# A change to a kernel

A Trainium2 kernel in raw Bass. Each change is traced through the code before it is run; then its result is given, and at the end why.

## The inputs

From the reference program:

~~~python
D_MODEL = 1024
BATCH = 1
SEQ = 256
DEPTH = 1
HEAD_DIM = 64
DSWA_PATTERNS = ((128, 1), (512, 4), (2048, 16))
DSWA_HEADS_PER_GROUP = 4
DSWA_GROUPS = len(DSWA_PATTERNS)
DSWA_HEADS = DSWA_GROUPS * DSWA_HEADS_PER_GROUP
FOX_HEADS = 8
ATTN_BLOCK = 128
NUM_BUCKETS = 32
MAX_DISTANCE = 2048
N_EXPERTS = 32
TOP_K = 4
D_FF_EXPERT = D_MODEL
SWIGLU_LIMIT = 7.0
SWIGLU_ALPHA = 1.702
EXPERT_BLOCK = 256
RMS_EPS = 1e-6
NEG_INF = -1e30
DSWA_WIDTH = DSWA_HEADS * HEAD_DIM
DSWA_OUT_WIDTH = DSWA_HEADS_PER_GROUP * HEAD_DIM
FOX_WIDTH = FOX_HEADS * HEAD_DIM
IN_PROJ_WIDTH = 3 * DSWA_WIDTH + 3 * FOX_WIDTH + FOX_HEADS + 2 * D_MODEL
kernel_name = "hybrid_dilated_fox_moe_layer"
_drawn_inputs = setup_inputs
def setup_inputs(seed: int = 0) -> dict:
    key = jax.random.key(seed)
    ks = jax.random.split(key, 20)
    f32 = jnp.float32
    nrm = lambda k, shape, s: jax.random.normal(k, shape, f32) * s
    return {
        "x": nrm(ks[0], (BATCH, SEQ, D_MODEL), 1.0),
        "ln1_g": 1.0 + nrm(ks[1], (DEPTH, D_MODEL), 0.02),
        "w_in": nrm(ks[2], (DEPTH, D_MODEL, IN_PROJ_WIDTH), D_MODEL ** -0.5),
        "b_forget": jnp.linspace(1.0, 6.0, FOX_HEADS, dtype=f32)[None, :] + nrm(ks[3], (DEPTH, FOX_HEADS), 0.1),
        "b_gate": nrm(ks[4], (DEPTH, 2 * D_MODEL), 0.1),
        "q_norm_a": 1.0 + nrm(ks[5], (DEPTH, HEAD_DIM), 0.02),
        "k_norm_a": 1.0 + nrm(ks[6], (DEPTH, HEAD_DIM), 0.02),
        "q_norm_b": 1.0 + nrm(ks[7], (DEPTH, HEAD_DIM), 0.02),
        "k_norm_b": 1.0 + nrm(ks[8], (DEPTH, HEAD_DIM), 0.02),
        "rel_bias": nrm(ks[9], (NUM_BUCKETS, DSWA_HEADS), 0.5),
        "w_branch_a": nrm(ks[10], (DEPTH, DSWA_OUT_WIDTH, D_MODEL), DSWA_OUT_WIDTH ** -0.5),
        "w_branch_b": nrm(ks[11], (DEPTH, FOX_WIDTH, D_MODEL), FOX_WIDTH ** -0.5),
        "w_out": nrm(ks[12], (DEPTH, D_MODEL, D_MODEL), D_MODEL ** -0.5),
        "ln2_g": 1.0 + nrm(ks[13], (DEPTH, D_MODEL), 0.02),
        "w_router": nrm(ks[14], (DEPTH, D_MODEL, N_EXPERTS), D_MODEL ** -0.5),
        "b_router": nrm(ks[15], (DEPTH, N_EXPERTS), 0.01),
        "w_gate_up": nrm(ks[16], (DEPTH, N_EXPERTS, D_MODEL, 2 * D_FF_EXPERT), D_MODEL ** -0.5),
        "b_gate_up": nrm(ks[17], (DEPTH, N_EXPERTS, 2 * D_FF_EXPERT), 0.01),
        "w_down": nrm(ks[18], (DEPTH, N_EXPERTS, D_FF_EXPERT, D_MODEL), D_FF_EXPERT ** -0.5),
        "b_down": nrm(ks[19], (DEPTH, N_EXPERTS, D_MODEL), 0.01),
    }
def setup_inputs(seed=0):
    import zlib
    import numpy as np
    out = dict(_drawn_inputs(seed))
    spreads = {}
    factors = {'ln1_g': 2.784,
     'b_gate': 2.881,
     'q_norm_a': 6.904,
     'k_norm_a': 4.896,
     'q_norm_b': 7.674,
     'k_norm_b': 3.592,
     'b_gate_up': 23.79,
     'b_down': 27.471,
     'ln2_g': 2.683,
     'b_router': 4.064}
    for name, (base, spread) in spreads.items():
        noise = np.random.default_rng([zlib.crc32(name.encode()), seed]).standard_normal(out[name].shape)
        drawn = base * np.exp(spread * noise) if base else spread * noise
        out[name] = __import__('jax').numpy.asarray(drawn.astype(out[name].dtype))
    for name, factor in factors.items():
        out[name] = (out[name] * factor).astype(out[name].dtype)
    return out
~~~

## The kernel

This version passes the check below. Parts that the changes do not touch are left out, as marked.

~~~python
from contextlib import ExitStack
import numpy as np
import concourse.bass as bass
from concourse import mybir
F32 = mybir.dt.float32
I32 = mybir.dt.int32
U32 = mybir.dt.uint32
ALU = mybir.AluOpType
ACT = mybir.ActivationFunctionType
AX_X = mybir.AxisListType.X
P = 128
D = 1024
SEQ = 256
TT = SEQ // P
KB = D // P
HD = 64
GROUPS, SLOTHEADS = 3, 4
AH = GROUPS * SLOTHEADS
AW = AH * HD
FH = 8
FW = FH * HD
EPS = 1e-6
NEG = -1e30
NB = 32
NE = 32
TOPK = 4
LIMIT, ALPHA = 7.0, 1.702
SLOTS = 64
MAXPASS = SEQ // SLOTS
BIG = 10000.0
RING = 6
EXTRA = 3
SLOT = 4096
BANK = 512
QKW = 2 * AW + 2 * FW
VW = AW + FW
IN_CHUNKS = [
# ... lines 38 to 49 left out
]
NQK = 6
NIN = len(IN_CHUNKS)
NSMALL = 12
GATE0 = 8
QK_BATCHES = [(0, 4, 0), (4, 2, 0), (6, 4, 1), (10, 2, 1), (12, 4, 2), (16, 4, 3)]
FLIP_AT = 2
TOEP = 2 * P + P
PAIRS = ([("a", t, s) for t in range(TT) for s in (0, 2)]
         + [("b", t, s) for t in range(TT) for s in (0, 2, 4, 6)])
NPAIR = len(PAIRS)
NPA = 2 * TT
NU = 2 * NPAIR
NUA = 2 * NPA
def keys(p):
    return (PAIRS[p][1] + 1) * P
def width(p):
    return keys(p) * (GROUPS if PAIRS[p][0] == "a" else 1)
def blocks(p):
    kind, t, _ = PAIRS[p]
    return [(i, g, k) for i in range(2) for g in range(GROUPS if kind == "a" else 1) for k in range(t + 1)]
PIECES = [(p, blocks(p)[n:n + 4]) for p in range(NPAIR) for n in range(0, len(blocks(p)), 4)]
NGATE = TT * (NIN - GATE0)
def attention_order():
    order, filled = [], 0
    def fill(count):
        nonlocal filled
        for _ in range(min(count, NGATE * KB - filled)):
            order.append(("fill", filled))
            filled += 1
# ... lines 80 to 96 left out
ATTENTION = attention_order()
def build(nc, a, out):
    with ExitStack() as ctx:
        def sb(name, shape, dt=F32):
            return ctx.enter_context(nc.sbuf_tensor(name, shape, dt))
        def sem(name):
            return ctx.enter_context(nc.semaphore(name))
        ring = [sb(f"ring{i}", [P, SLOT]) for i in range(RING)]
        ps = [ctx.enter_context(nc.psum_tensor(f"ps{i}", [P, 2 * BANK], F32)) for i in range(4)]
        def bank(i):
            return ps[i // 2][:, (i % 2) * BANK:(i % 2 + 1) * BANK]
        xres = sb("xres", [P, TT, D])
# ... lines 109 to 114 left out
        reg_r = sb("reg_r", [P, AH * SEQ])
# ... lines 116 to 119 left out
        merged = h
# ... lines 121 to 123 left out
        hn = h
        hT = reg_t[:, :].rearrange("p (k s) -> p k s", k=KB)
# ... lines 126 to 131 left out
        bdown = reg_r[:, 2 * D:3 * D]
# ... lines 133 to 137 left out
        rel = reg_b[0:NB, 3 * TOEP:3 * TOEP + AH]
        vflat = vals[:, :, :].rearrange("p t d -> p (t d)")
        hw = TT * TOPK * NE
        hit = vflat[:, 0:hw].rearrange("p (t k e) -> p t k e", t=TT, k=TOPK)
        ghit = vflat[:, hw:2 * hw].rearrange("p (t k e) -> p t k e", t=TT, k=TOPK)
        GT = vflat[0:NE, 2 * hw:2 * hw + SEQ]
        logits, mask, G, posm = (vflat[:, 3 * hw + i * TT * NE:3 * hw + (i + 1) * TT * NE]
                                 .rearrange("p (t e) -> p t e", t=TT) for i in range(4))
        at = [0]
        def take(n):
            at[0] += n
            assert at[0] <= TT * QKW
            return reg_a[:, at[0] - n:at[0]]
# ... lines 151 to 161 left out
        table = reg_b[:, SLOT + 264:SLOT + 264 + 5 * (MAXPASS * NE + 1)].rearrange("p (e c) -> p e c", c=5)
        zeros = h[:, 0, 0:SEQ]
        ident = sb("ident", [P, P])
# ... lines 165 to 174 left out
        thr = sb("thr", [P, MAXPASS - 1])
        g1 = sb("g1", [P, KB])
        g2 = sb("g2", [P, KB])
        gain = sb("gain", [P, 4])
        fbias = sb("fbias", [P, FH])
        rbias = sb("rbias", [P, NE])
        wr = sb("wr", [P, KB, NE])
        stat = sb("stat", [P, 4, TT])
        qstat = sb("qstat", [P, 2, TT, QKW // HD])
        fz = sb("fz", [P, TT, FH])
        fw = sb("fw", [P, 3, TT, FH])
        logf = sb("logf", [P, TT, FH])
# ... lines 187 to 200 left out
        over = sb("over", [P, MAXPASS - 1])
        more = sb("more", [P, 1])
        counts = sb("counts", [P, 3], I32)
        scratch = nc.dram_tensor("rel_rows", [AH * TOEP], F32, kind="Internal")
# ... lines 205 to 207 left out
        gbias_in, ebias_in, x2_in = sem("gbias_in"), sem("ebias_in"), sem("x2_in")
# ... lines 209 to 221 left out
        oT_ps, oT_act, oT_dve, br_ps, br_mul, merged_ok = (sem(n) for n in (
            "oT_ps", "oT_act", "oT_dve", "br_ps", "br_mul", "merged_ok"))
        mT_ps, mT_ok, wo_ps, x1_ok = (sem(n) for n in ("mT_ps", "mT_ok", "wo_ps", "x1_ok"))
        sq2, var2, std2, rstd2, hn_ok, h2_ps, h2_ok = (sem(n) for n in (
            "sq2", "var2", "std2", "rstd2", "hn_ok", "h2_ps", "h2_ok"))
        lg_ps, lg_ok, tops, topm, gexp2, rt, mask_ok = (sem(n) for n in (
            "lg_ps", "lg_ok", "tops", "topm", "gexp2", "rt", "mask_ok"))
        pos_ps, GT_ps, GT_ok, tab_ok, cnt_ok = (sem(n) for n in ("pos_ps", "GT_ps", "GT_ok", "tab_ok", "cnt_ok"))
        zero_ok = sem("zero_ok")
        col_ok, pick_ok, gpick_ok, xg_ps, xg_ok, gp_ps, gp_ok = (sem(n) for n in (
            "col_ok", "pick_ok", "gpick_ok", "xg_ps", "xg_ok", "gp_ps", "gp_ok"))
        gu_ps, g_ok, sig_ok, u_ok, ug_ok, mid_ok, midT_ps, midT_ok = (sem(n) for n in (
# ... lines 234 to 240 left out
        def landing(n):
            s = n % RING
            return 16 * (n // RING + 1) + (16 if s in extra and n >= extra[s] else 0)
        pre_land = [max([landing(n) for n in range(n_pre) if n % RING == s]) for s in range(RING)] + [0] * EXTRA
        PER = 6
        def eslot(c, odd):
            return RING + c if odd and c < EXTRA else (n_pre + c) % RING
        w_in = a["w_in"][0]
        def expert_load(eng, e, c, odd):
            slot, done = slots[eslot(c, odd)], landed[eslot(c, odd)]
            if c < 4:
                j, kh = c // 2, c % 2
                src = a["w_gate_up"][0][bass.ds(e, 1)].rearrange(
                    "o (p k) (w j c) -> p (o k) w j c", k=KB, w=2, j=2)[:, kh * 4:kh * 4 + 4, :, j, :]
                dst = slot.rearrange("p (k w c) -> p k w c", k=4, w=2)
                for w in range(2):
                    eng.dma_start(dst[:, :, w, :], src[:, :, w, :]).then_inc(done, 16)
            else:
                kh = c - 4
                src = a["w_down"][0][bass.ds(e, 1)].rearrange("o (k p) c -> p (o k) c", p=P)[:, kh * 4:kh * 4 + 4, :]
                eng.dma_start(slot.rearrange("p (k c) -> p k c", k=4), src).then_inc(done, 16)
        def eland(c):
            return 32 if c < 4 else 16
        block = ctx.enter_context(nc.Block())
        @block.sync
        def _(sp):
# ... lines 267 to 273 left out
            def in_chunk_read(n):
                if n < GATE0:
                    sp.wait_ge(proj, 2 * (n + 1))
                else:
                    sp.wait_ge(gate_ps, TT * (n - GATE0 + 1))
# ... lines 279 to 301 left out
            def load_first(t, e, odd):
                sp.wait_ge(used, t * 3 - 5)
                expert_load(sp, e, 0, odd)
                sp.wait_ge(gu_ps, t * 2 - 3)
                expert_load(sp, e, 1, odd)
                sp.wait_ge(used, t * 3 - 4)
                expert_load(sp, e, 2, odd)
            def load_last(t, e):
                sp.wait_ge(gu_ps, t * 2)
                expert_load(sp, e, 3, False)
                sp.wait_ge(used, t * 3)
                expert_load(sp, e, 4, False)
                sp.wait_ge(dn_ps, t)
                expert_load(sp, e, 5, False)
            with sp.Fori(0, (NE - 2) // 2) as i:
                for u in range(2):
                    load_first(i * 2 + (u + 2), i * 2 + (u + 2), u == 1)
                    load_last(i * 2 + (u + 1), i * 2 + (u + 1))
            load_last(NE - 1, NE - 1)
            sp.wait_ge(cnt_ok, 4)
            passes = sp.value_load(counts[0:1, 1:2], min_val=1, max_val=MAXPASS)
            with sp.If(passes > 1):
# ... lines 324 to 337 left out
        def _(pool):
# ... lines 339 to 367 left out
            for i in range(NGATE):
                pool.wait_ge(gate_raw, i + 1)
                o = (i // TT) * BANK
                g = gates[:, i % TT, o:o + BANK]
                pool.tensor_tensor(g, g, gate_bias[:, o:o + BANK], ALU.add).then_inc(gate_z, 1)
            pool.wait_ge(tab_ok, 1)
            pool.wait_ge(cnt_ok, 4)
            pairs = pool.value_load(counts[0:1, 2:3], min_val=NE // 2, max_val=MAXPASS * NE // 2)
            def select(t, odd, first):
                pool.tensor_copy(cols, table[:, bass.ds(t, 1), :].rearrange("p o c -> p (o c)")).then_inc(col_ok, 1)
                pool.wait_ge(col_ok, t + 1)
                if not first:
                    pool.wait_ge(xg_ps, t)
                    pool.wait_ge(gp_ps, t)
                pool.tensor_tensor(sel_e[:, odd, :], ones[:, 0:SLOTS], cols[:, 4:5].to_broadcast([P, SLOTS]), ALU.mult)
                for tt in range(TT):
                    last = pool.tensor_scalar(pick[:, tt, :], slot_no[:, 0:SLOTS], cols[:, tt:tt + 1], None,
                                              ALU.is_equal)
                last.then_inc(pick_ok, 1)
                for tt in range(TT):
                    last = pool.tensor_scalar(gpick[:, tt, :], slot_no[:, :], cols[:, tt:tt + 1],
                                              cols[:, 2 + tt:3 + tt], ALU.is_equal, ALU.mult)
                last.then_inc(gpick_ok, 1)
            select(0, 0, True)
            with pool.Fori(0, pairs) as i:
                for u in range(2):
                    pool.wait_ge(gpick_ok, i * 2 + (u + 1))
                    select(i * 2 + (u + 1), 1 - u, False)
        @block.scalar
        def _(act):
# ... lines 398 to 400 left out
            small = [
                (fbias[:, :], a["b_forget"][0:1, :].to_broadcast([P, FH])),
                (g2[:, :], a["ln2_g"][0].rearrange("(p k) -> p k", k=KB)),
                (rbias[:, :], a["b_router"][0:1, :].to_broadcast([P, NE])),
                (wr[:, :, :], a["w_router"][0].rearrange("(p k) e -> p k e", k=KB)),
            ]
            for i, n in enumerate(("q_norm_a", "k_norm_a", "q_norm_b", "k_norm_b")):
                for half in range(2):
                    small.append((gain[half * HD:(half + 1) * HD, i:i + 1], a[n].rearrange("o d -> d o")))
            assert len(small) == NSMALL
            for t in range(TT):
                act.wait_ge(x_in, 16 * TT)
                if t:
                    act.wait_ge(sq1, t)
                act.activation(hT[:, 0:4, :].rearrange("p k s -> p (k s)"), xres[:, t, :], ACT.Square,
                               accum_out=stat[:, 0, t:t + 1]).then_inc(sq1, 1)
            act.wait_ge(var1, 1)
            act.activation(stat[:, 2, :], stat[:, 1, :], ACT.Sqrt).then_inc(std1, 1)
# ... lines 419 to 468 left out
            act.wait_ge(oT_ps, 1)
            act.activation(oT[:, :, 0:P], ps[0][:, 0:6 * P].rearrange("p (k s) -> p k s", k=6), ACT.Copy).then_inc(oT_act, 1)
            for t in range(TT):
                act.wait_ge(mT_ps, t + 1)
                act.activation(mT[:, :, t * P:(t + 1) * P], ps[t][:, :].rearrange("p (k s) -> p k s", k=KB),
                               ACT.Copy).then_inc(mT_ok, 1)
            for t in range(TT):
                act.wait_ge(x1_ok, 2 * (t + 1))
                act.activation(merged[:, t, :], xres[:, t, :], ACT.Square, accum_out=stat[:, 0, t:t + 1]).then_inc(sq2, 1)
            act.wait_ge(var2, 1)
            act.activation(stat[:, 2, :], stat[:, 1, :], ACT.Sqrt).then_inc(std2, 1)
            act.wait_ge(topm, 1)
            for t in range(TT):
                act.activation(egate[:, t, :], top[:, t, 0:TOPK], ACT.Exp, bias=ntop[:, t:t + 1],
                               accum_out=esum[:, t:t + 1]).then_inc(gexp2, 1)
            act.wait_ge(GT_ps, 1)
            act.activation(GT, bank(5)[0:NE, 0:SEQ], ACT.Copy).then_inc(GT_ok, 1)
            act.wait_ge(cnt_ok, 4)
            steps = act.value_load(counts[0:1, 0:1], min_val=NE, max_val=MAXPASS * NE)
            act.wait_ge(gp_ps, 1)
            act.activation(gpickT, bank(7)[:, 0:TT * P], ACT.Copy).then_inc(gp_ok, 1)
            with act.Fori(0, steps) as t:
                for j in range(2):
                    act.wait_ge(g_ok, 2 * t + j + 1)
                    act.activation(glu_s, glu_g, ACT.Sigmoid, scale=ALPHA).then_inc(sig_ok, 1)
# ... lines 494 to 506 left out
        def _(dve):
# ... lines 508 to 516 left out
            for i in range(4):
                t, half = i // 2, i % 2
                dve.wait_ge(hT_ps, i + 1)
                dve.tensor_tensor(hT[:, 4 * half:4 * half + 4, t * P:(t + 1) * P],
                                  bank(i).rearrange("p (k s) -> p k s", k=4),
                                  g1[:, 4 * half:4 * half + 4].unsqueeze(2).to_broadcast([P, 4, P]),
                                  ALU.mult).then_inc(hT_ok, 1)
            dve.wait_ge(rel_ps, 1)
            dve.tensor_tensor(rrow, bank(4)[0:AH, 0:TOEP], rmask, ALU.add).then_inc(rel_ok, 1)
            dve.wait_ge(small_in, 16 * NSMALL)
            for i in (0, 2):
                dve.tensor_scalar(gain[:, i:i + 1], gain[:, i:i + 1], HD ** -0.5, None, ALU.mult).then_inc(gain_ok, 1)
            for c in range(GATE0):
                dve.wait_ge(proj, 2 * c + 2)
# ... lines 531 to 575 left out
            def attn_out(n, u0, u1, src, dst):
                dve.wait_ge(pr_ok, u1)
                dve.reciprocal(rden[:, u0:u1], den[:, u0:u1]).then_inc(rden_ok, 1)
                dve.wait_ge(rden_ok, n)
                dve.wait_ge(pv, 1 + max(i for i, (p, _) in enumerate(PIECES) if 2 * p < u1))
                dve.tensor_tensor(dst.rearrange("p (u d) -> p u d", d=HD), src.rearrange("p (u d) -> p u d", d=HD),
                                  rden[:, u0:u1].unsqueeze(2).to_broadcast([P, u1 - u0, HD]), ALU.mult).then_inc(o_ok, 1)
# ... lines 583 to 627 left out
            for i in range(2 * TT):
                t, n = i // 2, i % 2
                dve.wait_ge(wo_ps, i + 1)
                xs = xres[:, t, n * BANK:(n + 1) * BANK]
                dve.tensor_tensor(xs, bank(4 + i), xs, ALU.add).then_inc(x1_ok, 1)
            dve.wait_ge(sq2, TT)
            dve.tensor_scalar(stat[:, 1, :], stat[:, 0, :], 1.0 / D, EPS, ALU.mult, ALU.add).then_inc(var2, 1)
            dve.wait_ge(std2, 1)
            dve.reciprocal(stat[:, 3, :], stat[:, 2, :]).then_inc(rstd2, 1)
            dve.wait_ge(rstd2, 1)
            for t in range(TT):
                dve.tensor_scalar(hn[:, t, :], xres[:, t, :], stat[:, 3, t:t + 1], None, ALU.mult).then_inc(hn_ok, 1)
            for i in range(4):
                t, half = i // 2, i % 2
                dve.wait_ge(h2_ps, i + 1)
                dve.tensor_tensor(hT[:, 4 * half:4 * half + 4, t * P:(t + 1) * P],
                                  bank(i).rearrange("p (k s) -> p k s", k=4),
                                  g2[:, 4 * half:4 * half + 4].unsqueeze(2).to_broadcast([P, 4, P]),
                                  ALU.mult).then_inc(h2_ok, 1)
            dve.wait_ge(lg_ps, 1)
            dve.tensor_tensor(logits[:, :, :], bank(4)[:, 0:TT * NE].rearrange("p (t e) -> p t e", t=TT),
                              rbias[:, :].unsqueeze(1).to_broadcast([P, TT, NE]), ALU.add).then_inc(lg_ok, 1)
            dve.wait_ge(lg_ok, 1)
            for t in range(TT):
                dve.max(top[:, t, :], logits[:, t, :]).then_inc(tops, 1)
            dve.wait_ge(tops, TT)
            for t in range(TT):
                dve.max_index(topi[:, t, :], top[:, t, :], logits[:, t, :]).then_inc(tops, 1)
            dve.tensor_scalar(ntop[:, :], top[:, :, 0], -1.0, None, ALU.mult).then_inc(topm, 1)
            dve.wait_ge(tops, 2 * TT)
            dve.tensor_copy(topf[:, :, :], topi[:, :, 0:TOPK]).then_inc(rt, 1)
            dve.wait_ge(rt, 1)
            hs = [P, TT, TOPK, NE]
            dve.tensor_tensor(hit, exp_no[:, :].unsqueeze(1).unsqueeze(1).to_broadcast(hs),
                              topf[:, :, :].unsqueeze(3).to_broadcast(hs), ALU.is_equal).then_inc(rt, 1)
            dve.wait_ge(rt, 2)
            dve.tensor_reduce(mask[:, :, :], hit.rearrange("p t k e -> p t e k"), AX_X,
                              ALU.add).then_inc(mask_ok, 1)
            dve.memset(table[:, :, :], BIG).then_inc(rt, 1)
            dve.wait_ge(gexp2, TT)
            dve.reciprocal(ersum[:, :], esum[:, :]).then_inc(rt, 1)
            dve.wait_ge(rt, 4)
            dve.tensor_tensor(egate[:, :, :], egate[:, :, :], ersum[:, :].unsqueeze(2).to_broadcast([P, TT, TOPK]),
                              ALU.mult).then_inc(rt, 1)
            dve.wait_ge(rt, 5)
            dve.tensor_tensor(ghit, hit, egate[:, :, :].unsqueeze(3).to_broadcast(hs),
                              ALU.mult).then_inc(rt, 1)
            dve.wait_ge(rt, 6)
            dve.tensor_reduce(G[:, :, :], ghit.rearrange("p t k e -> p t e k"), AX_X,
                              ALU.add).then_inc(rt, 1)
            dve.wait_ge(pos_ps, 1)
            dve.scalar_tensor_tensor(out=posm[:, :, :], in0=mask[:, :, :], scalar=-BIG,
                                     in1=bank(4)[:, 0:TT * NE].rearrange("p (t e) -> p t e", t=TT), op0=ALU.mult,
                                     op1=ALU.add).then_inc(rt, 1)
            dve.tensor_reduce(cmax[:, :], bank(4)[:, TT * NE:(TT + 1) * NE], AX_X, ALU.max).then_inc(cnt_ok, 1)
            dve.wait_ge(rt, 8)
            for q in range(MAXPASS):
                for t in range(TT):
                    dve.tensor_scalar(table[:, q * NE:(q + 1) * NE, t], posm[:, t, :], BIG - SLOTS * q, None,
                                      ALU.add)
                    dve.tensor_copy(table[:, q * NE:(q + 1) * NE, 2 + t], G[:, t, :])
                last = dve.tensor_copy(table[:, q * NE:(q + 1) * NE, 4], ident[:, 0:NE])
            last.then_inc(tab_ok, 1)
            dve.wait_ge(cnt_ok, 1)
            dve.tensor_scalar(over[:, :], thr[:, :], cmax[:, 0:1], None, ALU.is_lt).then_inc(rt, 1)
            dve.wait_ge(rt, 9)
            dve.tensor_reduce(more[:, :], over[:, :], AX_X, ALU.add).then_inc(rt, 1)
            dve.wait_ge(rt, 10)
            dve.tensor_scalar(counts[:, 0:1], more[:, :], float(NE), float(NE), ALU.mult, ALU.add).then_inc(cnt_ok, 1)
            dve.tensor_scalar(counts[:, 1:2], more[:, :], 1.0, None, ALU.add).then_inc(cnt_ok, 1)
            dve.tensor_scalar(counts[:, 2:3], more[:, :], NE / 2, NE / 2, ALU.mult, ALU.add).then_inc(cnt_ok, 1)
            def gathered(t):
                dve.wait_ge(xg_ps, t + 1)
                dve.tensor_tensor(xT, bank(4).rearrange("p (k s) -> p k s", k=KB),
                                  g2[:, :].unsqueeze(2).to_broadcast([P, KB, SLOTS]), ALU.mult).then_inc(xg_ok, 1)
# ... lines 703 to 728 left out
        def _(pe):
# ... lines 730 to 740 left out
            def project(c):
                w = IN_CHUNKS[c][1]
                wt = ring[c % RING][:, 0:KB * w].rearrange("p (k c) -> p k c", k=KB)
                dma_done(c)
                for t in range(TT):
                    if c >= 2:
                        pe.wait_ge((ev_act, ev_dve)[t], c - 1)
                    for k in range(KB):
                        last = pe.matmul(bank((2 * c + t) % 4)[:, 0:w], hT[:, k, t * P:(t + 1) * P], wt[:, k, :],
                                         start=(k == 0), stop=(k == KB - 1))
                    last.then_inc(proj, 1)
            def fill(n):
                i, k = n // KB, n % KB
                c, t = GATE0 + i // TT, i % TT
                if k == 0:
                    dma_done(c)
                    if i:
                        pe.wait_ge(gate_raw, i)
                wt = ring[c % RING][:, 0:KB * BANK].rearrange("p (k c) -> p k c", k=KB)
                mm = pe.matmul(bank(5), hT[:, k, t * P:(t + 1) * P], wt[:, k, :], start=(k == 0), stop=(k == KB - 1))
                if k == KB - 1:
                    mm.then_inc(gate_ps, 1)
# ... lines 763 to 786 left out
            def cumulate():
                pe.wait_ge(logf_ok, 1)
                pe.wait_ge(consts, 13)
                pe.matmul(bank(6)[:, 0:FH], tri_le[:, :], logf[:, 0, :], start=True, stop=True)
                pe.matmul(bank(6)[:, FH:2 * FH], ones[:, :], logf[:, 0, :], start=True, stop=False)
                pe.matmul(bank(6)[:, FH:2 * FH], tri_le[:, :], logf[:, 1, :], start=False, stop=True)
                pe.matmul(bank(7)[0:FH, 0:P], logf[:, 0, :], tri_le[:, :], start=True, stop=True)
                pe.matmul(bank(7)[0:FH, P:SEQ], logf[:, 0, :], ones[:, :], start=True, stop=False)
                pe.matmul(bank(7)[0:FH, P:SEQ], logf[:, 1, :], tri_le[:, :], start=False, stop=True).then_inc(cum_ps, 1)
# ... lines 796 to 812 left out
            def turn(n):
                p, bs = PIECES[n]
                pe.wait_ge(pr_ok, 2 * p + 2)
                if n:
                    pe.wait_ge(pT_ok, n)
                for m, (i, g, k) in enumerate(bs):
                    o = g * keys(p) + k * P
                    last = pe.transpose(bank(4)[:, m * P:(m + 1) * P], probs[p % 2][:, i, o:o + P], ident[:, :])
                last.then_inc(pT_ps, 1)
# ... lines 822 to 881 left out
                                     w[:, (k % 4) * D + n * BANK:(k % 4) * D + (n + 1) * BANK],
                                     start=(k == 0), stop=(k == KB - 1))
                last.then_inc(wo_ps, 1)
            for i in range(4):
                t, half = i // 2, i % 2
                pe.wait_ge(hn_ok, t + 1)
                for k in range(4):
                    last = pe.transpose(bank(i)[:, k * P:(k + 1) * P],
                                        hn[:, t, :].rearrange("p (q k) -> p k q", k=KB)[:, 4 * half + k, :], ident[:, :])
                last.then_inc(h2_ps, 1)
            pe.wait_ge(h2_ok, 4)
            for t in range(TT):
                for k in range(KB):
                    last = pe.matmul(bank(4)[:, t * NE:(t + 1) * NE], hT[:, k, t * P:(t + 1) * P], wr[:, k, :],
                                     start=(k == 0), stop=(k == KB - 1))
            last.then_inc(lg_ps, 1)
            pe.wait_ge(mask_ok, 1)
            pe.matmul(bank(4)[:, 0:NE], tri_lt[:, :], mask[:, 0, :], start=True, stop=True)
            pe.matmul(bank(4)[:, NE:2 * NE], ones[:, :], mask[:, 0, :], start=True, stop=False)
            pe.matmul(bank(4)[:, NE:2 * NE], tri_lt[:, :], mask[:, 1, :], start=False, stop=True)
            pe.matmul(bank(4)[:, 2 * NE:3 * NE], ones[:, :], mask[:, 0, :], start=True, stop=False)
            pe.matmul(bank(4)[:, 2 * NE:3 * NE], ones[:, :], mask[:, 1, :], start=False, stop=True).then_inc(pos_ps, 1)
            pe.wait_ge(rt, 7)
            for t in range(TT):
                last = pe.transpose(bank(5)[0:NE, t * P:(t + 1) * P], G[:, t, :], ident[:, :])
            last.then_inc(GT_ps, 1)
            pe.wait_ge(GT_ok, 1)
            pe.wait_ge(ebias_in, 32)
            for t in range(TT):
                for n in range(2):
                    pe.matmul(bank(2 * t + n), GT[:, t * P:(t + 1) * P], bdown[0:NE, n * BANK:(n + 1) * BANK],
                              start=True, stop=False, skip_group_check=True)
            def gather(t):
                pe.wait_ge(pick_ok, t + 1)
                for k in range(KB):
                    for tt in range(TT):
                        last = pe.matmul(bank(4)[:, k * SLOTS:(k + 1) * SLOTS],
                                         hn[:, tt, :].rearrange("p (q k) -> p k q", k=KB)[:, k, :], pick[:, tt, :],
                                         start=(tt == 0), stop=(tt == TT - 1))
                last.then_inc(xg_ps, 1)
            def turn_gates(t):
                pe.wait_ge(gpick_ok, t + 1)
                for tt in range(TT):
                    last = pe.transpose(bank(7)[:, tt * P:(tt + 1) * P], gpick[:, tt, :], ident[:, :])
                last.then_inc(gp_ps, 1)
            def turn_mid(t, j):
                pe.wait_ge(mid_ok, t * 2 + (j + 1))
                if j:
                    pe.wait_ge(midT_ok, t * 2 + 1)
                for b in range(2):
                    last = pe.transpose(bank(7)[:, (2 * j + b) * P:(2 * j + b + 1) * P], mid[:, b * P:(b + 1) * P],
                                        ident[:, :])
                last.then_inc(midT_ps, 1)
            def chunk(i, u, c):
                s = eslot(c, u == 1)
                uses = i + 1 if c < EXTRA else i * 2 + (u + 1)
                pe.wait_ge(landed[s], uses * eland(c) + pre_land[s])
            def down(i, u, half):
                chunk(i, u, 4 + half)
                pe.wait_ge(midT_ok, i * 4 + (2 * u + half + 1))
                w = slots[eslot(4 + half, u == 1)]
                for k in range(4):
                    for n in range(2):
                        last = pe.matmul(bank(6)[n * SLOTS:(n + 1) * SLOTS, :],
                                         midT[:, half, k % 2, (k // 2) * SLOTS:(k // 2 + 1) * SLOTS],
                                         w[:, k * D + n * BANK:k * D + (n + 1) * BANK],
                                         start=(half == 0 and k == 0), stop=(half == 1 and k == 3))
                last.then_inc((used, dn_ps)[half], 1)
            pe.wait_ge(cnt_ok, 4)
            pairs = pe.value_load(counts[0:1, 2:3], min_val=NE // 2, max_val=MAXPASS * NE // 2)
            gather(0)
            turn_gates(0)
            with pe.Fori(0, pairs) as i:
                for u in range(2):
                    t = i * 2 + u
                    pe.wait_ge(xg_ok, t + 1)
# ... lines 958 to 974 left out
                    turn_mid(t, 0)
                    gather(t + 1)
                    turn_mid(t, 1)
                    for half in range(2):
                        down(i, u, half)
                    turn_gates(t + 1)
                    pe.wait_ge(yb_ok, t + 1)
                    for tt in range(TT):
                        for n in range(2):
                            pe.matmul(bank(2 * tt + n), gpickT[n * SLOTS:(n + 1) * SLOTS, tt * P:(tt + 1) * P],
                                      yb[n * SLOTS:(n + 1) * SLOTS, :], start=False, stop=False,
                                      skip_group_check=True).then_inc(scat[2 * tt + n], 1)
def _tables():
    max_exact, max_distance = NB // 2, 2048
    dist = 2 * P - 1 - np.arange(TOEP)
    n = np.maximum(dist, 0)
    large = max_exact + (np.log(np.maximum(n, 1).astype(np.float64) / max_exact) / np.log(max_distance / max_exact)
                         * (NB - max_exact)).astype(np.int64)
    bucket = np.where(n < max_exact, n, np.minimum(large, NB - 1))
    onehot = ((np.arange(NB)[:, None] == bucket[None, :]) & (dist >= 0)[None, :]).astype(np.float32)
    reach = np.zeros((AH, TOEP), np.float32)
    for g, (window, dilation) in enumerate(((128, 1), (512, 4), (2048, 16))):
        ok = (dist >= 0) & (dist % dilation == 0) & (dist <= window)
        reach[g * SLOTHEADS:(g + 1) * SLOTHEADS] = np.where(ok, 0.0, NEG)
    return onehot, reach
_INS = ["x", "ln1_g", "w_in", "b_forget", "b_gate", "q_norm_a", "k_norm_a", "q_norm_b", "k_norm_b", "rel_bias",
        "w_branch_a", "w_branch_b", "w_out", "ln2_g", "w_router", "b_router", "w_gate_up", "b_gate_up", "w_down",
        "b_down"]
def kernel(**inputs):
# ... lines 1004 to 1011 left out
    for name, v in given.items():
        arrays[f"in_{name}"] = v
        args[name] = nc.dram_tensor(f"in_{name}", v.shape, _mybir.dt.from_np(v.dtype), kind="ExternalInput").ap()
    out = nc.dram_tensor("out_0", (1, SEQ, D), F32, kind="ExternalOutput").ap()
# ... lines 1016 to 1019 left out
~~~

## The check

Each version is built for the chip and then run in the instruction-level simulator with its race detector on. The run must end, and the outputs must be finite and agree with the reference within bounds. A version can fail by a data race, a semaphore race, a deadlock, NaN or inf, wrong values, a read of memory that it has not written, or a refusal by the build. The simulator fills memory that was never written with NaN and refuses most reads of bytes that still belong to an earlier tile. The race detector takes semaphore waits and drains, with what follows from them, as order. Queue order serves between TensorE's matmuls and transposes, except in the row-tile case below; on another engine it does not order a compute instruction's write after an earlier compute instruction's read, whatever the distance. It also counts as data races, when nothing orders them, two engines on one PSUM bank and 32-partition quadrant, reads included; two matmuls from different row tiles of one tiling mode into one bank and quadrant; and two Pool instructions in which different Q7 cores both read or both write the same 16 partitions, the cores being counted from each operand's start partition. A wait on an engine's compute instruction covers its earlier compute instructions. Most reads of SBUF or PSUM bytes last written under another tensor's name are refused, padding included.

## Change 1, to the kernel above

~~~diff
--- before.py
+++ after.py
@@ -50,7 +50,7 @@
 ]
 NQK = 6
 NIN = len(IN_CHUNKS)
-NSMALL = 12
+NSMALL = 20
 GATE0 = 8
 QK_BATCHES = [(0, 4, 0), (4, 2, 0), (6, 4, 1), (10, 2, 1), (12, 4, 2), (16, 4, 3)]
 FLIP_AT = 2
@@ -138,6 +138,7 @@
         rel = reg_b[0:NB, 3 * TOEP:3 * TOEP + AH]
         vflat = vals[:, :, :].rearrange("p t d -> p (t d)")
         hw = TT * TOPK * NE
+        x1T = vflat[:, 512:512 + KB * SEQ].rearrange("p (k s) -> p k s", k=KB)
         hit = vflat[:, 0:hw].rearrange("p (t k e) -> p t k e", t=TT, k=TOPK)
         ghit = vflat[:, hw:2 * hw].rearrange("p (t k e) -> p t k e", t=TT, k=TOPK)
         GT = vflat[0:NE, 2 * hw:2 * hw + SEQ]
@@ -175,11 +176,13 @@
         thr = sb("thr", [P, MAXPASS - 1])
         g1 = sb("g1", [P, KB])
         g2 = sb("g2", [P, KB])
+        g2r = sb("g2r", [P, KB])
         gain = sb("gain", [P, 4])
         fbias = sb("fbias", [P, FH])
         rbias = sb("rbias", [P, NE])
         wr = sb("wr", [P, KB, NE])
         stat = sb("stat", [P, 4, TT])
+        ssq = sb("ssq", [P, TT, 2])
         qstat = sb("qstat", [P, 2, TT, QKW // HD])
         fz = sb("fz", [P, TT, FH])
         fw = sb("fw", [P, 3, TT, FH])
@@ -222,12 +225,12 @@
         oT_ps, oT_act, oT_dve, br_ps, br_mul, merged_ok = (sem(n) for n in (
             "oT_ps", "oT_act", "oT_dve", "br_ps", "br_mul", "merged_ok"))
         mT_ps, mT_ok, wo_ps, x1_ok = (sem(n) for n in ("mT_ps", "mT_ok", "wo_ps", "x1_ok"))
-        sq2, var2, std2, rstd2, hn_ok, h2_ps, h2_ok = (sem(n) for n in (
-            "sq2", "var2", "std2", "rstd2", "hn_ok", "h2_ps", "h2_ok"))
+        sq2, norm2, std2, hn_ok, x1T_ps, x1T_act, x1T_dve = (sem(n) for n in (
+            "sq2", "norm2", "std2", "hn_ok", "x1T_ps", "x1T_act", "x1T_dve"))
         lg_ps, lg_ok, tops, topm, gexp2, rt, mask_ok = (sem(n) for n in (
             "lg_ps", "lg_ok", "tops", "topm", "gexp2", "rt", "mask_ok"))
         pos_ps, GT_ps, GT_ok, tab_ok, cnt_ok = (sem(n) for n in ("pos_ps", "GT_ps", "GT_ok", "tab_ok", "cnt_ok"))
-        zero_ok = sem("zero_ok")
+        zero_ok, wr_ok = sem("zero_ok"), sem("wr_ok")
         col_ok, pick_ok, gpick_ok, xg_ps, xg_ok, gp_ps, gp_ok = (sem(n) for n in (
             "col_ok", "pick_ok", "gpick_ok", "xg_ps", "xg_ok", "gp_ps", "gp_ok"))
         gu_ps, g_ok, sig_ok, u_ok, ug_ok, mid_ok, midT_ps, midT_ok = (sem(n) for n in (
@@ -313,11 +316,14 @@
                 expert_load(sp, e, 4, False)
                 sp.wait_ge(dn_ps, t)
                 expert_load(sp, e, 5, False)
-            with sp.Fori(0, (NE - 2) // 2) as i:
+            with sp.Fori(0, (NE - 4) // 2) as i:
                 for u in range(2):
                     load_first(i * 2 + (u + 2), i * 2 + (u + 2), u == 1)
                     load_last(i * 2 + (u + 1), i * 2 + (u + 1))
-            load_last(NE - 1, NE - 1)
+            for e in range(NE - 3, NE):
+                if e > NE - 3:
+                    load_first(e, e, e % 2 == 1)
+                load_last(e, e)
             sp.wait_ge(cnt_ok, 4)
             passes = sp.value_load(counts[0:1, 1:2], min_val=1, max_val=MAXPASS)
             with sp.If(passes > 1):
@@ -371,8 +377,6 @@
                 g = gates[:, i % TT, o:o + BANK]
                 pool.tensor_tensor(g, g, gate_bias[:, o:o + BANK], ALU.add).then_inc(gate_z, 1)
             pool.wait_ge(tab_ok, 1)
-            pool.wait_ge(cnt_ok, 4)
-            pairs = pool.value_load(counts[0:1, 2:3], min_val=NE // 2, max_val=MAXPASS * NE // 2)
             def select(t, odd, first):
                 pool.tensor_copy(cols, table[:, bass.ds(t, 1), :].rearrange("p o c -> p (o c)")).then_inc(col_ok, 1)
                 pool.wait_ge(col_ok, t + 1)
@@ -389,6 +393,9 @@
                                               cols[:, 2 + tt:3 + tt], ALU.is_equal, ALU.mult)
                 last.then_inc(gpick_ok, 1)
             select(0, 0, True)
+            pool.wait_ge(tab_ok, MAXPASS + 1)
+            pool.wait_ge(cnt_ok, 4)
+            pairs = pool.value_load(counts[0:1, 2:3], min_val=NE // 2, max_val=MAXPASS * NE // 2)
             with pool.Fori(0, pairs) as i:
                 for u in range(2):
                     pool.wait_ge(gpick_ok, i * 2 + (u + 1))
@@ -402,11 +409,13 @@
                 (fbias[:, :], a["b_forget"][0:1, :].to_broadcast([P, FH])),
                 (g2[:, :], a["ln2_g"][0].rearrange("(p k) -> p k", k=KB)),
                 (rbias[:, :], a["b_router"][0:1, :].to_broadcast([P, NE])),
-                (wr[:, :, :], a["w_router"][0].rearrange("(p k) e -> p k e", k=KB)),
+                (wr[:, :, :], a["w_router"][0].rearrange("(k p) e -> p k e", k=KB)),
             ]
             for i, n in enumerate(("q_norm_a", "k_norm_a", "q_norm_b", "k_norm_b")):
                 for half in range(2):
                     small.append((gain[half * HD:(half + 1) * HD, i:i + 1], a[n].rearrange("o d -> d o")))
+            for k in range(KB):
+                small.append((g2r[:, k:k + 1], a["ln2_g"][0:1, k * P:(k + 1) * P].rearrange("o d -> d o")))
             assert len(small) == NSMALL
             for t in range(TT):
                 act.wait_ge(x_in, 16 * TT)
@@ -472,21 +481,28 @@
                 act.wait_ge(mT_ps, t + 1)
                 act.activation(mT[:, :, t * P:(t + 1) * P], ps[t][:, :].rearrange("p (k s) -> p k s", k=KB),
                                ACT.Copy).then_inc(mT_ok, 1)
-            for t in range(TT):
-                act.wait_ge(x1_ok, 2 * (t + 1))
-                act.activation(merged[:, t, :], xres[:, t, :], ACT.Square, accum_out=stat[:, 0, t:t + 1]).then_inc(sq2, 1)
-            act.wait_ge(var2, 1)
+            for i in range(2 * TT):
+                t, n = i // 2, i % 2
+                act.wait_ge(x1_ok, i + 1)
+                hs = slice(n * BANK, (n + 1) * BANK)
+                act.activation(merged[:, t, hs], xres[:, t, hs], ACT.Square,
+                               accum_out=ssq[:, t, n:n + 1]).then_inc(sq2, 1)
+                if n == 0:
+                    act.wait_ge(x1T_ps, i + 1)
+                    act.activation(x1T[:, 0:4, t * P:(t + 1) * P], bank(i).rearrange("p (k s) -> p k s", k=4),
+                                   ACT.Copy).then_inc(x1T_act, 1)
+            act.wait_ge(norm2, 2)
             act.activation(stat[:, 2, :], stat[:, 1, :], ACT.Sqrt).then_inc(std2, 1)
             act.wait_ge(topm, 1)
             for t in range(TT):
                 act.activation(egate[:, t, :], top[:, t, 0:TOPK], ACT.Exp, bias=ntop[:, t:t + 1],
                                accum_out=esum[:, t:t + 1]).then_inc(gexp2, 1)
-            act.wait_ge(GT_ps, 1)
-            act.activation(GT, bank(5)[0:NE, 0:SEQ], ACT.Copy).then_inc(GT_ok, 1)
             act.wait_ge(cnt_ok, 4)
             steps = act.value_load(counts[0:1, 0:1], min_val=NE, max_val=MAXPASS * NE)
             act.wait_ge(gp_ps, 1)
             act.activation(gpickT, bank(7)[:, 0:TT * P], ACT.Copy).then_inc(gp_ok, 1)
+            act.wait_ge(GT_ps, 1)
+            act.activation(GT, bank(6)[0:NE, 0:SEQ], ACT.Copy).then_inc(GT_ok, 1)
             with act.Fori(0, steps) as t:
                 for j in range(2):
                     act.wait_ge(g_ok, 2 * t + j + 1)
@@ -524,6 +540,8 @@
             dve.wait_ge(rel_ps, 1)
             dve.tensor_tensor(rrow, bank(4)[0:AH, 0:TOEP], rmask, ALU.add).then_inc(rel_ok, 1)
             dve.wait_ge(small_in, 16 * NSMALL)
+            dve.tensor_tensor(wr[:, :, :], wr[:, :, :], g2r[:, :].unsqueeze(2).to_broadcast([P, KB, NE]),
+                              ALU.mult).then_inc(wr_ok, 1)
             for i in (0, 2):
                 dve.tensor_scalar(gain[:, i:i + 1], gain[:, i:i + 1], HD ** -0.5, None, ALU.mult).then_inc(gain_ok, 1)
             for c in range(GATE0):
@@ -630,24 +648,23 @@
                 dve.wait_ge(wo_ps, i + 1)
                 xs = xres[:, t, n * BANK:(n + 1) * BANK]
                 dve.tensor_tensor(xs, bank(4 + i), xs, ALU.add).then_inc(x1_ok, 1)
-            dve.wait_ge(sq2, TT)
-            dve.tensor_scalar(stat[:, 1, :], stat[:, 0, :], 1.0 / D, EPS, ALU.mult, ALU.add).then_inc(var2, 1)
+                if n:
+                    dve.wait_ge(x1T_ps, i + 1)
+                    dve.tensor_copy(x1T[:, 4:8, t * P:(t + 1) * P],
+                                    bank(i).rearrange("p (k s) -> p k s", k=4)).then_inc(x1T_dve, 1)
+            dve.wait_ge(sq2, 2 * TT)
+            dve.tensor_tensor(stat[:, 0, :], ssq[:, :, 0], ssq[:, :, 1], ALU.add).then_inc(norm2, 1)
+            dve.wait_ge(norm2, 1)
+            dve.tensor_scalar(stat[:, 1, :], stat[:, 0, :], 1.0 / D, EPS, ALU.mult, ALU.add).then_inc(norm2, 1)
             dve.wait_ge(std2, 1)
-            dve.reciprocal(stat[:, 3, :], stat[:, 2, :]).then_inc(rstd2, 1)
-            dve.wait_ge(rstd2, 1)
-            for t in range(TT):
-                dve.tensor_scalar(hn[:, t, :], xres[:, t, :], stat[:, 3, t:t + 1], None, ALU.mult).then_inc(hn_ok, 1)
-            for i in range(4):
-                t, half = i // 2, i % 2
-                dve.wait_ge(h2_ps, i + 1)
-                dve.tensor_tensor(hT[:, 4 * half:4 * half + 4, t * P:(t + 1) * P],
-                                  bank(i).rearrange("p (k s) -> p k s", k=4),
-                                  g2[:, 4 * half:4 * half + 4].unsqueeze(2).to_broadcast([P, 4, P]),
-                                  ALU.mult).then_inc(h2_ok, 1)
+            dve.reciprocal(stat[:, 3, :], stat[:, 2, :]).then_inc(norm2, 1)
+            dve.wait_ge(norm2, 3)
             dve.wait_ge(lg_ps, 1)
-            dve.tensor_tensor(logits[:, :, :], bank(4)[:, 0:TT * NE].rearrange("p (t e) -> p t e", t=TT),
-                              rbias[:, :].unsqueeze(1).to_broadcast([P, TT, NE]), ALU.add).then_inc(lg_ok, 1)
-            dve.wait_ge(lg_ok, 1)
+            for t in range(TT):
+                dve.scalar_tensor_tensor(out=logits[:, t, :], in0=bank(0)[:, t * NE:(t + 1) * NE],
+                                         scalar=stat[:, 3, t:t + 1], in1=rbias[:, :], op0=ALU.mult,
+                                         op1=ALU.add).then_inc(lg_ok, 1)
+            dve.wait_ge(lg_ok, TT)
             for t in range(TT):
                 dve.max(top[:, t, :], logits[:, t, :]).then_inc(tops, 1)
             dve.wait_ge(tops, TT)
@@ -663,16 +680,17 @@
             dve.wait_ge(rt, 2)
             dve.tensor_reduce(mask[:, :, :], hit.rearrange("p t k e -> p t e k"), AX_X,
                               ALU.add).then_inc(mask_ok, 1)
-            dve.memset(table[:, :, :], BIG).then_inc(rt, 1)
+            for t in range(TT):
+                dve.tensor_scalar(hn[:, t, :], xres[:, t, :], stat[:, 3, t:t + 1], None, ALU.mult).then_inc(hn_ok, 1)
             dve.wait_ge(gexp2, TT)
             dve.reciprocal(ersum[:, :], esum[:, :]).then_inc(rt, 1)
-            dve.wait_ge(rt, 4)
+            dve.wait_ge(rt, 3)
             dve.tensor_tensor(egate[:, :, :], egate[:, :, :], ersum[:, :].unsqueeze(2).to_broadcast([P, TT, TOPK]),
                               ALU.mult).then_inc(rt, 1)
-            dve.wait_ge(rt, 5)
+            dve.wait_ge(rt, 4)
             dve.tensor_tensor(ghit, hit, egate[:, :, :].unsqueeze(3).to_broadcast(hs),
                               ALU.mult).then_inc(rt, 1)
-            dve.wait_ge(rt, 6)
+            dve.wait_ge(rt, 5)
             dve.tensor_reduce(G[:, :, :], ghit.rearrange("p t k e -> p t e k"), AX_X,
                               ALU.add).then_inc(rt, 1)
             dve.wait_ge(pos_ps, 1)
@@ -680,19 +698,18 @@
                                      in1=bank(4)[:, 0:TT * NE].rearrange("p (t e) -> p t e", t=TT), op0=ALU.mult,
                                      op1=ALU.add).then_inc(rt, 1)
             dve.tensor_reduce(cmax[:, :], bank(4)[:, TT * NE:(TT + 1) * NE], AX_X, ALU.max).then_inc(cnt_ok, 1)
-            dve.wait_ge(rt, 8)
+            dve.wait_ge(rt, 7)
             for q in range(MAXPASS):
-                for t in range(TT):
-                    dve.tensor_scalar(table[:, q * NE:(q + 1) * NE, t], posm[:, t, :], BIG - SLOTS * q, None,
-                                      ALU.add)
-                    dve.tensor_copy(table[:, q * NE:(q + 1) * NE, 2 + t], G[:, t, :])
-                last = dve.tensor_copy(table[:, q * NE:(q + 1) * NE, 4], ident[:, 0:NE])
-            last.then_inc(tab_ok, 1)
+                rows = table[:, q * NE:(q + 1) * NE, :].rearrange("p e c -> p c e")
+                dve.tensor_scalar(rows[:, 0:TT, :], posm[:, :, :], BIG - SLOTS * q, None, ALU.add)
+                dve.tensor_copy(rows[:, TT:2 * TT, :], G[:, :, :])
+                dve.tensor_copy(rows[:, 2 * TT, :], ident[:, 0:NE]).then_inc(tab_ok, 1)
+            dve.memset(table[:, MAXPASS * NE, :], BIG).then_inc(tab_ok, 1)
             dve.wait_ge(cnt_ok, 1)
             dve.tensor_scalar(over[:, :], thr[:, :], cmax[:, 0:1], None, ALU.is_lt).then_inc(rt, 1)
+            dve.wait_ge(rt, 8)
+            dve.tensor_reduce(more[:, :], over[:, :], AX_X, ALU.add).then_inc(rt, 1)
             dve.wait_ge(rt, 9)
-            dve.tensor_reduce(more[:, :], over[:, :], AX_X, ALU.add).then_inc(rt, 1)
-            dve.wait_ge(rt, 10)
             dve.tensor_scalar(counts[:, 0:1], more[:, :], float(NE), float(NE), ALU.mult, ALU.add).then_inc(cnt_ok, 1)
             dve.tensor_scalar(counts[:, 1:2], more[:, :], 1.0, None, ALU.add).then_inc(cnt_ok, 1)
             dve.tensor_scalar(counts[:, 2:3], more[:, :], NE / 2, NE / 2, ALU.mult, ALU.add).then_inc(cnt_ok, 1)
@@ -882,17 +899,19 @@
                                      w[:, (k % 4) * D + n * BANK:(k % 4) * D + (n + 1) * BANK],
                                      start=(k == 0), stop=(k == KB - 1))
                 last.then_inc(wo_ps, 1)
-            for i in range(4):
+            pe.wait_ge(wr_ok, 1)
+            for i in range(2 * TT):
                 t, half = i // 2, i % 2
-                pe.wait_ge(hn_ok, t + 1)
+                pe.wait_ge(x1_ok, i + 1)
                 for k in range(4):
-                    last = pe.transpose(bank(i)[:, k * P:(k + 1) * P],
-                                        hn[:, t, :].rearrange("p (q k) -> p k q", k=KB)[:, 4 * half + k, :], ident[:, :])
-                last.then_inc(h2_ps, 1)
-            pe.wait_ge(h2_ok, 4)
-            for t in range(TT):
+                    b = 4 * half + k
+                    last = pe.transpose(bank(i)[:, k * P:(k + 1) * P], xres[:, t, b * P:(b + 1) * P], ident[:, :])
+                last.then_inc(x1T_ps, 1)
+            pe.wait_ge(x1T_act, TT)
+            for t in range(TT):
+                pe.wait_ge(x1T_dve, t + 1)
                 for k in range(KB):
-                    last = pe.matmul(bank(4)[:, t * NE:(t + 1) * NE], hT[:, k, t * P:(t + 1) * P], wr[:, k, :],
+                    last = pe.matmul(bank(0)[:, t * NE:(t + 1) * NE], x1T[:, k, t * P:(t + 1) * P], wr[:, k, :],
                                      start=(k == 0), stop=(k == KB - 1))
             last.then_inc(lg_ps, 1)
             pe.wait_ge(mask_ok, 1)
@@ -901,16 +920,13 @@
             pe.matmul(bank(4)[:, NE:2 * NE], tri_lt[:, :], mask[:, 1, :], start=False, stop=True)
             pe.matmul(bank(4)[:, 2 * NE:3 * NE], ones[:, :], mask[:, 0, :], start=True, stop=False)
             pe.matmul(bank(4)[:, 2 * NE:3 * NE], ones[:, :], mask[:, 1, :], start=False, stop=True).then_inc(pos_ps, 1)
-            pe.wait_ge(rt, 7)
-            for t in range(TT):
-                last = pe.transpose(bank(5)[0:NE, t * P:(t + 1) * P], G[:, t, :], ident[:, :])
-            last.then_inc(GT_ps, 1)
-            pe.wait_ge(GT_ok, 1)
-            pe.wait_ge(ebias_in, 32)
-            for t in range(TT):
-                for n in range(2):
-                    pe.matmul(bank(2 * t + n), GT[:, t * P:(t + 1) * P], bdown[0:NE, n * BANK:(n + 1) * BANK],
-                              start=True, stop=False, skip_group_check=True)
+            def start_sums():
+                pe.wait_ge(GT_ok, 1)
+                pe.wait_ge(ebias_in, 32)
+                for t in range(TT):
+                    for n in range(2):
+                        pe.matmul(bank(2 * t + n), GT[:, t * P:(t + 1) * P], bdown[0:NE, n * BANK:(n + 1) * BANK],
+                                  start=True, stop=False, skip_group_check=True)
             def gather(t):
                 pe.wait_ge(pick_ok, t + 1)
                 for k in range(KB):
@@ -947,11 +963,14 @@
                                          w[:, k * D + n * BANK:k * D + (n + 1) * BANK],
                                          start=(half == 0 and k == 0), stop=(half == 1 and k == 3))
                 last.then_inc((used, dn_ps)[half], 1)
-            pe.wait_ge(cnt_ok, 4)
-            pairs = pe.value_load(counts[0:1, 2:3], min_val=NE // 2, max_val=MAXPASS * NE // 2)
+            pe.wait_ge(hn_ok, TT)
             gather(0)
             turn_gates(0)
-            with pe.Fori(0, pairs) as i:
+            pe.wait_ge(rt, 6)
+            for t in range(TT):
+                last = pe.transpose(bank(6)[0:NE, t * P:(t + 1) * P], G[:, t, :], ident[:, :])
+            last.then_inc(GT_ps, 1)
+            def step_pair(i, first):
                 for u in range(2):
                     t = i * 2 + u
                     pe.wait_ge(xg_ok, t + 1)
@@ -975,6 +994,8 @@
                     turn_mid(t, 0)
                     gather(t + 1)
                     turn_mid(t, 1)
+                    if first and u == 0:
+                        start_sums()
                     for half in range(2):
                         down(i, u, half)
                     turn_gates(t + 1)
@@ -984,6 +1005,11 @@
                             pe.matmul(bank(2 * tt + n), gpickT[n * SLOTS:(n + 1) * SLOTS, tt * P:(tt + 1) * P],
                                       yb[n * SLOTS:(n + 1) * SLOTS, :], start=False, stop=False,
                                       skip_group_check=True).then_inc(scat[2 * tt + n], 1)
+            step_pair(0, True)
+            pe.wait_ge(cnt_ok, 4)
+            pairs = pe.value_load(counts[0:1, 2:3], min_val=NE // 2, max_val=MAXPASS * NE // 2)
+            with pe.Fori(1, pairs) as i:
+                step_pair(i, False)
 def _tables():
     max_exact, max_distance = NB // 2, 2048
     dist = 2 * P - 1 - np.arange(TOEP)
~~~

### Trace

1. Hunks in order.
- `NSMALL` 12 to 20; `x1T` = vflat[512:2560]; new tiles `g2r`, `ssq`.
- Semaphores `var2, rstd2, h2_ps, h2_ok` give way to `norm2, x1T_ps, x1T_act, x1T_dve`; `wr_ok` is added.
- SP: the expert loop is shortened and its tail unrolled.
- Pool: `select(0)` moves before the `cnt_ok` wait; a wait on `tab_ok` 5 follows.
- ACT: `wr` is loaded as (k p); eight `g2r` DMAs; Square by halves; `x1T` copies from banks 0 and 2; the GT copy moves later, to bank 6.
- DVE: `wr` is scaled; `x1T` copies from banks 1 and 3; new norm; logits from bank 0; `hn` later; `rt` renumbered; table written in bigger pieces.
- PE: transposes of `xres`; logits in bank 0; GT in bank 6; `start_sums` inside the first step; first pair peeled.

2. `NSMALL`: `small` has 4 + 8 entries, and `for k in range(KB)` adds 8, giving 20. The assert holds. DVE waits 16 * 20 = 320 before reading `wr` and `g2r`. The issuing loop is among the lines left out.

3. Router layout. `g2r[:, k]` holds ln2_g[128k + p], `wr` holds row 128k + p, and the transpose takes `xres[:, t, b*P:(b+1)*P]` with b = 4*half + k, so x1T[p, b, s] = x1[s, 128b + p]. The contraction matches. The logit is rstd * (x · g·w) + rbias, the same algebra. `gather` still uses (p k) with `g2`, and `hn` keeps `stat[:, 3]` without the gain, as before.

4. Does `x1T` fit? VW = 768 + 512 = 1280, so vflat is 2560 wide and 512 + 2048 = 2560. It covers GT (512:768) and logits, mask, G, posm (768:1024). Logits are first written after `dve.wait_ge(lg_ps, 1)`, when all PE reads of x1T are complete. GT is written by ACT after `GT_ps`, later still. Old `vals` readers are PE matmuls issued before `x1T_ps`. The tensor name is the same, `vals`. Closed.

5. The x1 phase by hand. DVE i=0: wo_ps 1, x1_ok 1. i=1: x1_ok 2, then it waits x1T_ps 2. PE has all four wo groups queued before its transposes, then does i=0 on x1_ok 1 and i=1 on x1_ok 2, which releases DVE. ACT i=0: Square, wait x1T_ps 1, copy bank 0; i=1: x1_ok 2, Square; i=2: x1T_ps 3, copy bank 2. DVE i=3: x1T_ps 4, bank 3. No cycle. DVE reads banks 4..7 while PE writes 0..3, and ACT and DVE hold different banks.

6. Does Square into `merged` hit PE's mT transposes? x1_ok 1 follows wo_ps 1, which PE issues after them. Closed.

7. Norm: ACT adds 4 to `sq2`; DVE waits 4, sums into stat 0 (norm2 1), waits 1, writes stat 1 (norm2 2), ACT Sqrt, reciprocal (norm2 3), wait 3. `stat[:, 0, :]` was last read on DVE for var1; DVE has since followed ACT's Sqrt, itself behind var1. The RAW and WAR pairs are ordered.

8. Logits. PE waits x1T_act 2 and x1T_dve 1, then 2. Bank 0 was last read by ACT's first copy, covered. DVE may still read bank 3 while t=0 writes bank 0: different banks. The second group's start at columns 32:64 clears bits of the finished first group only; the Trainium skill's PSUM page says data is kept. `scalar_tensor_tensor` has one PSUM input, legal. lg_ok reaches 2.

9. `rt`: topf 1, hit 2, ersum 3, egate 4, ghit 5, G 6, posm 7, over 8, more 9. DVE waits are 1, 2, 3, 4, 5, 7, 8, 9, each the true producer, and PE's 6 is G. No slip.

10. `hn` is written after sq2 4 (ACT's junk writes done) and norm2 3; its xres source passed through ACT's x1_ok wait. PE gathers after hn_ok 2 and pick_ok 1. Fine.

11. Table. The q loop writes rows 32q..32q+31, columns 0:2, 2:4 and 4, every column. Row 128 is memset. tab_ok is 1 to 4 in the loop, 5 at the memset. Pool's `wait_ge(tab_ok, 1)` covers q=0's earlier instructions; `select(0)` reads row 0 only, while DVE writes rows 32 and above: disjoint bytes. Later rows follow tab_ok 5. With pairs = 16 the last select reads row 32, written; with 64, row 128. The old overlapping memset needs no replacement. The shapes [P,2,32] agree.

12. Bank 4: the pos matmuls follow mask_ok, behind DVE's x1 reads. `gather(0)` waits pick_ok 1, which follows tab_ok 1, which follows the posm and cmax reads. Closed without the old cnt_ok wait.

13. Banks 6 and 7. `turn_gates(0)` writes bank 7 after DVE's x1 read of it. G's transposes go to bank 6, last read at x1 i=2. ACT copies bank 7 after gp_ps 1, then bank 6 after GT_ps. Can `turn_mid(0, 0)` overwrite bank 7 early? It waits mid_ok 1, which rests on `sig_ok`, issued by ACT after both copies; the middle of that chain is partly left out. `down` writes bank 6 after `start_sums` waited GT_ok. Whether gate/up matmuls touch bank 6 is in omitted lines 958 to 974; no printed line shows it.

14. `start_sums` clears banks 0..3 and adds the bias at t=0, after `turn_mid(0, 1)` and before the first scatter, which is at the end of the same u=0 step. It therefore cannot erase a scatter. The previous readers (ACT banks 0 and 2, DVE 1 and 3 and logits) are covered by x1T_act, x1T_dve and mask_ok. Row tiles: K=32 at row 0, then K=64 scatters at row 64 in banks 1 and 3. `pe.wait_ge(yb_ok, t+1)` lies between, and yb depends on dn_ps, issued after `start_sums`. `bdown` is read later now; it lies in `reg_r`, 3072 wide, too small for a 4096-wide slot.

15. Peeling. `step_pair(0, True)` covers t=0 and 1; `Fori(1, pairs)` continues at t=2. Waits such as `uses = i + 1` are plain integers for i=0. Pool's `select(1)` needs cnt_ok 4, which DVE reaches with no PE dependence beyond pos_ps. ACT waits cnt_ok 4 before gp_ps, also satisfiable.

16. SP tail. The loop, i = 0..13, issues first(2), last(1), ..., first(29), last(28). The tail gives last(29), first(30), last(30), first(31), last(31). last(29) waits gu_ps 58, used 87, dn_ps 29: experts 0..28, all loaded. first(30) needs used 85, gu_ps 57 and used 86, already met. last(31) needs experts through 30, whose loads precede it. Each slot keeps its own load order: chunks 0..2 of even experts in ring slots, odd in extras, 3..5 in order. Landed counts are unchanged, so delay is the only effect.

17. Space grows by 48 data bytes; one semaphore more. Removed names could only matter in omitted lines. Fp32 reordering of the logits could flip a near tie in top-4, a small risk.

18. Weighing: no step ended in a fault. The riskiest access is the late bias start on banks 0..3 with GT in bank 6, closed by `pe.wait_ge(GT_ok, 1)` ahead of both the sums and `down`. The forecast is a pass, with residual doubt in the omitted gate/up lines.

Verdict before the run: it passes the check (chance of passing: 85 in 100).

### Result

The version failed with a data race.

~~~text
RaceCondition: Single-core race (core 0)
READ(reg_r) without proper synchronization with prior op WRITE(reg_r) that updates ebias_in to 16, but this READ only waited on ebias_in >= 0. The prior op is SDMA packets on HWDGE queue of Activation (qActDynamicHW) engines 0,1,2,3,4,5,6,7,8,9,10,11,12,13,14,15 (#27 on engine 0).
Prior Instruction I-886 : ACT DMACopy wait:S[zero_ok]>=1 out=[dt.float32@reg_r_set:[[3072, 32], [1, 2048]]] in=[dt.float32@in_b_gate_up_set:[[2048, 32], [1, 2048]]] queue=qActDynamicHW mode=Copy oob_is_err=True cce_op=AluOpType.bypass single_packet=False ant_dge_precooked=True  update:S[ebias_in]+=16
Current Instruction I-2084 :  PE Matmult wait:S[xg_ok]>=1 out=[dt.float32@ps2_set:[[1024, 64], [1, 512]]] in=[dt.float32@reg_r_set:[[3072, 128], [1024, 2], [1, 256]], dt.float32@reg_b_set+4224:[[5120, 128], [1, 64]]] start_tensor_calc=True stop_tensor_calc=False tile_size=(128, 64) tile_position=(0, 0) 
~~~

## Trying a fix

The message sets a PE matmul, I-2084, against ACT's DMA I-886, which loads `b_gate_up` into `reg_r` and raises `ebias_in` to 16. The matmul waits only for `xg_ok` 1, writes 512 columns of ps2 and reads two 256-wide runs of `reg_r`, 1024 apart: likely a first gate/up bias product. Before the change `pe.wait_ge(ebias_in, 32)` stood ahead of the expert loop and covered these products as well as `bdown`. The change moved it into `start_sums`, which runs only after `turn_mid(0, 1)`, so step 0's products come first. `xg_ok` carries no order with that DMA. A repair has to put the full count ahead of `step_pair(0, True)`; the later `bdown` reads are then covered too, while `start_sums` can stay late, keeping `GT_ok`.

~~~diff
--- before.py
+++ after.py
@@ -923,5 +923,4 @@
             def start_sums():
                 pe.wait_ge(GT_ok, 1)
-                pe.wait_ge(ebias_in, 32)
                 for t in range(TT):
                     for n in range(2):
@@ -1006,4 +1005,5 @@
                                       yb[n * SLOTS:(n + 1) * SLOTS, :], start=False, stop=False,
                                       skip_group_check=True).then_inc(scat[2 * tt + n], 1)
+            pe.wait_ge(ebias_in, 32)
             step_pair(0, True)
             pe.wait_ge(cnt_ok, 4)
~~~

Every matmul of every step now follows both full bias loads, so neither the gate/up products nor the `bdown` sums can read ahead of them. No count or space changes. The loads sit in left-out ACT lines, likely before the expert steps, since the old PE wait also preceded its loop; a deadlock is therefore unlikely. The remaining doubt is a second fault later in the peeled pair, whose middle is left out. Chance of passing: 88 in 100.

The patched version passed the check.

The pass confirms that the full `ebias_in` count ahead of `step_pair(0, True)` closes the race; the patched version was not run on a chip. It cures the fault by restoring the order that the old wait gave. `gather(0)`, `turn_gates(0)` and the GT transposes still run ahead of the wait, and `start_sums` stays late, so nothing of the change is given up. Two sentences of the try go too far. A repair need only put the full count ahead of the first product that reads `reg_r`, inside `step_pair` or before it; and `gather(0)` and `turn_gates(0)`, which belong to step 0, do not follow the bias loads and need not, as they read neither bias. The try placed the bias loads and the gate/up reader in left-out lines, marked likely.

## Why change 1 failed

A wait orders what its engine issues after it, and what other engines do once they have waited for that; it does nothing for what the engine issued before. A DMA's data has landed only at the full increment, as the Trainium skill's DMA page says. Before the change one PE wait for 32, the full count of two transfers, stood ahead of `gather(0)` and so covered every reader of either bias. Inside `start_sums` it protected only what followed there.

A chip has the same race. A late transfer would give a wrong bias, though an early one may usually win (not run).

The trace in hindsight. Step 14 went wrong. It noted "`bdown` is read later now" and checked only that reader and the space in `reg_r`; it never named `ebias_in` or the other transfer behind its count. Step 1 recorded `start_sums` without the wait that moved with it, and step 15 followed the peeled pair without asking what now ran ahead of that wait.

Printed code pointed to the second use. The value 32 is two increments of 16, while `bdown` is one array, `reg_r[:, 2 * D:3 * D]`; the 2048 columns below it fit one row of `b_gate_up`, whose width is `2 * D_FF_EXPERT`. Pool also builds `sel_e` from the expert column in every `select`, with `select(0, 0, True)` serving the first step, which is what choosing a per-expert bias needs. Gate and up likely finish before `turn_mid`, hence before `start_sums`.

Step 18 named the late bias start as riskiest but closed it with `pe.wait_ge(GT_ok, 1)`, which orders GT and not the bias DMAs.

To carry over. When a change moves a DMA wait into a later helper, account for every transfer behind its count and find each one's first reader, since waits are inherited by everything issued after them on that engine.
